# A change to a kernel

A Trainium2 kernel in raw Bass. Each change is traced through the code before it is run; then its result is given, and at the end why.

## The inputs

From the reference program:

~~~python
D_MODEL = 1024
BATCH = 1
SEQ = 512
DEPTH = 2
N_MIXERS = 2
N_HEADS = 8
QK_NOPE_DIM = 128
QK_ROPE_DIM = 64
V_HEAD_DIM = 128
Q_LORA_RANK = 512
KV_LORA_RANK = 256
ROPE_THETA = 10000.0
Q_BLOCK = 128
POOL_WINDOWS = (2, 4, 8, 16)
N_POOL_GROUPS = len(POOL_WINDOWS)
POOL_GROUP_DIM = D_MODEL // N_POOL_GROUPS
D_FF_DENSE = 2688
N_EXPERTS = 8
TOP_K = 2
D_FF_EXPERT = 1344
MOE_BLOCK = 256
RMS_EPS = 1e-6
N_MLA_LAYERS = (DEPTH + 1) // 2
N_POOL_LAYERS = DEPTH // 2
kernel_name = "hybrid_mla_pool_moe_decoder"
_drawn_inputs = setup_inputs
def setup_inputs(seed: int = 0) -> dict:
    key = jax.random.key(seed)
    ks = iter(jax.random.split(key, 32))
    def w(shape, fan_in):
        return jax.random.normal(next(ks), shape, jnp.float32) * (fan_in ** -0.5)
    def gain(shape):
        return 1.0 + 0.05 * jax.random.normal(next(ks), shape, jnp.float32)
    LA, LB = N_MLA_LAYERS, N_POOL_LAYERS
    x = jax.random.normal(next(ks), (BATCH, SEQ, D_MODEL), jnp.float32)
    positions = (jnp.arange(SEQ, dtype=jnp.int32)[None, :]
                 + jax.random.randint(next(ks), (BATCH, 1), 0, 1024, dtype=jnp.int32))
    return {
        "x": x,
        "positions": positions,
        "attn_norm": gain((DEPTH, D_MODEL)),
        "ffn_norm": gain((DEPTH, D_MODEL)),
        "mla_w_down": w((LA, D_MODEL, Q_LORA_RANK + KV_LORA_RANK + QK_ROPE_DIM), D_MODEL),
        "mla_q_norm": gain((LA, Q_LORA_RANK)),
        "mla_w_uq": w((LA, Q_LORA_RANK, N_HEADS * (QK_NOPE_DIM + QK_ROPE_DIM)), Q_LORA_RANK),
        "mla_kv_norm": gain((LA, KV_LORA_RANK)),
        "mla_w_ukv": w((LA, KV_LORA_RANK, N_HEADS * (QK_NOPE_DIM + V_HEAD_DIM)), KV_LORA_RANK),
        "mla_w_o": w((LA, N_HEADS * V_HEAD_DIM, D_MODEL), N_HEADS * V_HEAD_DIM),
        "pool_w": w((LB, N_POOL_GROUPS, POOL_GROUP_DIM, POOL_GROUP_DIM), POOL_GROUP_DIM),
        "pool_scale": gain((LB, D_MODEL)),
        "ffn_w_gate": w((LA, D_MODEL, D_FF_DENSE), D_MODEL),
        "ffn_w_up": w((LA, D_MODEL, D_FF_DENSE), D_MODEL),
        "ffn_w_down": w((LA, D_FF_DENSE, D_MODEL), D_FF_DENSE),
        "moe_router": w((LB, D_MODEL, N_EXPERTS), D_MODEL),
        "moe_w_gate": w((LB, N_EXPERTS, D_MODEL, D_FF_EXPERT), D_MODEL),
        "moe_w_up": w((LB, N_EXPERTS, D_MODEL, D_FF_EXPERT), D_MODEL),
        "moe_w_down": w((LB, N_EXPERTS, D_FF_EXPERT, D_MODEL), D_FF_EXPERT),
        "final_norm": gain((D_MODEL,)),
    }
def setup_inputs(seed=0):
    import zlib
    import numpy as np
    out = dict(_drawn_inputs(seed))
    spreads = {}
    factors = {'mla_q_norm': 2.741}
    for name, (base, spread) in spreads.items():
        noise = np.random.default_rng([zlib.crc32(name.encode()), seed]).standard_normal(out[name].shape)
        drawn = base * np.exp(spread * noise) if base else spread * noise
        out[name] = __import__('jax').numpy.asarray(drawn.astype(out[name].dtype))
    for name, factor in factors.items():
        out[name] = (out[name] * factor).astype(out[name].dtype)
    return out
~~~

## The kernel

This version passes the check below. Parts that the changes do not touch are left out, as marked.

~~~python
from contextlib import ExitStack
import concourse.bass as bass
import numpy as np
from concourse import mybir
F32 = mybir.dt.float32
F32R = mybir.dt.float32r
BF16 = mybir.dt.bfloat16
I32 = mybir.dt.int32
ACT = mybir.ActivationFunctionType
ALU = mybir.AluOpType
AX = mybir.AxisListType
P = 128
# ... lines 13 to 18 left out
ROPE = 64
VD = 128
QR = 512
KVR = 256
DOWN = QR + KVR + ROPE
# ... lines 24 to 28 left out
FE = 1344
FEF = FE // P
FTAIL = FE - FEF * P
# ... lines 32 to 38 left out
C = 144
CH = C // 2
NARROW = 128
JMAX = E + 2 * S // (C + 1) + 1
# ... lines 43 to 45 left out
YPIECES = 2 * (FI - 2)
YZERO = -(-(JMAX - E) * C // YPIECES)
# ... lines 48 to 52 left out
NU = 18
RAWS = 9
HIS = 6
# ... lines 56 to 61 left out
UNIT = 1024
# ... lines 63 to 65 left out
class plan_weights:
    def __init__(self):
        self.at = {}
# ... lines 69 to 82 left out
        for _ in range(3):
            for _ in range((FEF - 2) // 2):
                add("step", (None,) * 6, range(6))
            add("tail", (None,) * 8, (0, 1, 6, 7, 2, 3, 4, 5), twice=(1,))
        last, uses, seen = {}, [0] * STAGES, {}
# ... lines 88 to 92 left out
        for place, times in seen.items():
# ... lines 94 to 98 left out
            if place[0] == "tail":
# ... lines 100 to 113 left out
def trunk(nc, a, out):
    plan = plan_weights()
    with ExitStack() as ctx:
        base = {}
        def sb(name, shape, dt=F32):
            t = ctx.enter_context(nc.sbuf_tensor(name, shape, dt))
            base[name] = nc.sbuf_base - 4 * int(np.prod(shape[1:]))
            return t
        def over(name, shape, host, at=0, dt=F32R):
            return nc.alloc_sbuf_tensor_at(name, shape, dt, offset=base[host] + 4 * at)
        def sem(name):
            return ctx.enter_context(nc.semaphore(name))
        bank = [ctx.enter_context(nc.psum_tensor(f"bank{b}", [P, 512], F32)) for b in range(8)]
        w_hi = sb("w_hi", [P, SLOTS, UNIT], F32R)
        w_lo = sb("w_lo", [P, SLOTS, UNIT], F32R)
        stage_own = sb("stage_own", [P, STAGES_OWN, UNIT])
        big_hi = sb("big_hi", [P, 8 * S], F32R)
        big_lo = sb("big_lo", [P, 8 * S], F32R)
        act_hi_mem = sb("act_hi_mem", [P, 6 * S], F32R)
        act_lo_mem = sb("act_lo_mem", [P, 6 * S], F32R)
        h = sb("h", [P, T, D])
        scratch = sb("scratch", [P, 9216])
        cos_t = sb("cos_t", [P, T, ROPE])
        sin_t = sb("sin_t", [P, T, ROPE])
        ident = sb("ident", [P, P])
        ident_b = sb("ident_b", [P, P], BF16)
# ... lines 140 to 146 stand in the diff
        qr_now = sb("qr_now", [P, S])
        router = sb("router", [P, KD, E])
        eps_t = sb("eps_t", [P, 1])
        warm = sb("warm", [P, 1])
        sumsq = sb("sumsq", [P, 24])
        rms = sb("rms", [P, 24])
        neg_max = sb("neg_max", [P, 8])
        row_sum = sb("row_sum", [P, 8])
        row_inv = sb("row_inv", [P, 8])
        picked = sb("picked", [P, T, E], BF16)
        gate0 = sb("gate0", [P, T])
        gate1 = sb("gate1", [P, T])
        dest = sb("dest", [P, 2 * T], I32)
        table = sb("table", [1, 32], I32)
        from_y = sb("from_y", [P, 2 * T], I32)
        gate_y = sb("gate_y", [P, 2 * T])
        spare_b = sb("spare_b", [P, T], BF16)
        slot_vals = sb("slot_vals", [P, T, 8])
        slot_info = sb("slot_info", [P, 8])
        slot_at = sb("slot_at", [P, 4], I32)
        posi = sb("posi", [P, T], I32)
        iota_e = sb("iota_e", [P, E])
        iota_j = sb("iota_j", [1, NJ])
        qn_hi, qn_lo, kn_hi, kn_lo = (over(name, [P, 2, S], "h", 2 * S * n)
                                      for n, name in enumerate(("qn_hi", "qn_lo", "kn_hi", "kn_lo")))
        q2 = over("q2", [P, 2, S], "big_hi", 6 * S)
        rotated = [over(f"rotated{t}", [P, H, 2, ROPE], "scratch", at) for t, at in enumerate((0, 1024, 3072, 4096))]
        kr_hi = over("kr_hi", [P, S], "krT")
        kr_lo = over("kr_lo", [P, S], "qr_now")
        raw_home = [("w_lo", 2 * UNIT * n) for n in range(4)] + [("big_lo", 2 * UNIT * n) for n in range(2)] + [
            ("stage_own", 2 * UNIT * n) for n in (1, 2, 0)]
        hi_home = [("w_hi", 2 * UNIT * n) for n in range(4)] + [("big_hi", 2 * UNIT * n) for n in range(2)]
        u_raw = [over(f"u_raw{n}", [P, 2 * UNIT], host, at, F32) for n, (host, at) in enumerate(raw_home)]
        u_lo = [over(f"u_lo{n}", [P, 2 * UNIT], host, at) for n, (host, at) in enumerate(raw_home)]
        u_hi = [over(f"u_hi{n}", [P, 2 * UNIT], host, at) for n, (host, at) in enumerate(hi_home)]
        nx_hi = over("nx_hi", [P, KD, P], "act_hi_mem")
        nx_lo = over("nx_lo", [P, KD, P], "act_lo_mem")
        na_hi = [over(f"na_hi{n}", [P, 4, P], "act_hi_mem", 1024 + 512 * n) for n in range(2)]
        na_lo = [over(f"na_lo{n}", [P, 4, P], "act_lo_mem", 1024 + 512 * n) for n in range(2)]
        na_silu = over("na_silu", [P, 512], "act_hi_mem", 2048, F32)
        na_nat = over("na_nat", [P, 512], "act_hi_mem", 2560, F32)
        n_y = over("n_y", [P, D], "act_lo_mem", 2048, F32)
        slot_of = over("slot_of", [P, T, P], "act_hi_mem", 2048, F32)
        late = over("late", [P, 16 * T], "act_lo_mem", 2048, F32)
        gain_last = over("gain_last", [P, D], "krT", 0, F32)
        hnT_hi, hnT_lo = (m[:, :].rearrange("p (k s) -> p k s", k=8) for m in (big_hi, big_lo))
        oT_hi, oT_lo, zT_hi, zT_lo = hnT_hi, hnT_lo, hnT_hi, hnT_lo
        cqT_hi, cqT_lo = (m[:, 0:4 * S].rearrange("p (k s) -> p k s", k=4) for m in (act_hi_mem, act_lo_mem))
        ckvT_hi, ckvT_lo = (m[:, 4 * S:6 * S].rearrange("p (k s) -> p k s", k=2) for m in (act_hi_mem, act_lo_mem))
        f_hi, f_lo = (m[:, 0:FG * S].rearrange("p (k s) -> p k s", k=FG) for m in (act_hi_mem, act_lo_mem))
        def view(at, n, k=None):
            v = scratch[:, at:at + n]
            return v if k is None else v.rearrange("p (k n) -> p k n", k=k)
        xn = view(0, T * D, T)
        zero_rows = scratch[:, 0:D]
        cn = view(5120, 1792, 2)
        krope_tmp = view(6912, 128, 2)
        gain_c = view(7040, QR + KVR)
        freq = view(5120, ROPE // 2)
        posf = view(5152, T)
        angle, turns, folded, over = (view(5184 + P * n, P, T) for n in range(4))
# ... lines 208 to 243 left out
        def n_landings(u, n):
            s, at = u % RAWS, u % NU
            each = n_dmas(s) + n_dmas(s + RAWS)
            return (n + u // NU) * (16 * each) + 16 * (n_dmas(s) + (n_dmas(at) if at >= RAWS else 0))
        def n_size(u):
            at = u % NU
            if at == NU - 1:
                return FTAIL, UNIT
# ... lines 252 to 355 left out
        n_landed = [sem(f"n_landed{s}") for s in range(RAWS)]
        n_hi = sem("n_hi")
        n_lo = sem("n_lo")
        n_used = sem("n_used")
        n_silu = sem("n_silu")
        n_prod = sem("n_prod")
        n_turned = sem("n_turned")
        n_act_hi = sem("n_act_hi")
# ... lines 364 to 397 left out
        def _(sp):
            def load(name, j, pieces, i=0, job=0):
                back = plan.back(name, j)
                if name in ("step", "tail"):
# ... lines 402 to 413 left out
            def rows(name, k):
# ... lines 415 to 417 left out
            for k in range(4):
                rows("down", k)
            x_in(1)
            for k in range(4, 6):
                rows("down", k)
            x_in(2)
            x_in(3)
            for k in range(6, 8):
                rows("down", k)
# ... lines 427 to 434 left out
            for k in range(8):
                rows("wo", k)
# ... lines 437 to 460 left out
            def expert_job(job, final=False):
# ... lines 462 to 479 left out
                load("tail", 0, lambda st: [(st, down_rows((FEF - 2) * P))], 0, job)
                load("tail", 1, lambda st: [(cols(st, 8, P)[:, :, q * FTAIL:(q + 1) * FTAIL],
                                             expert_cols(w, e, FEF, FTAIL)) for q, w in enumerate((m_gate, m_up))], 0, job)
                sp.wait_ge(scattered, 16 * 2 * T)
                sp.wait_ge(xT_done, 1)
                load("tail", 2, lambda st: [(st, down_rows((FEF - 1) * P))], 0, job)
                load("tail", 3, lambda st: [(st[0:FTAIL, :], down_rows(FEF * P, FTAIL))], 0, job)
                if not final:
                    for j, (w, f) in enumerate(((m_gate, 0), (m_up, 0), (m_gate, 1), (m_up, 1))):
                        load("tail", 4 + j, lambda st: [(cols(st, 8, P), expert_cols(w, e_next, f))], 0, job)
# ... lines 490 to 494 left out
            def unit(u, e, n):
                at = u % NU
                if 6 <= u < RAWS:
                    name, j, i = (("step", 3, 3), ("step", 5, 3), ("tail", 1, 0))[u - 6]
                    sp.wait_ge(expert_used, plan.unit(name, j, i, before_last) + (1 + AHEAD - plan.split))
                sp.wait_ge(n_used, n * NU + (u + 1))
                raw, sem_ = u_raw[u % RAWS], n_landed[u % RAWS]
                for f in range(3):
# ... lines 503 to 509 left out
                    elif at == NU - 1 and f == 2:
                        sp.dma_start(raw[0:FTAIL, 0:D], m_down[bass.ds(e, 1), FEF * P:FE, :].rearrange("o p n -> p (o n)")
# ... lines 512 to 521 left out
            for u in range(RAWS):
                unit(u, e_first, 0)
            with sp.Fori(0, narrow) as n:
# ... lines 525 to 527 left out
                for u in range(RAWS, NU + RAWS):
# ... lines 529 to 531 left out
            for u in range(RAWS, NU):
                unit(u, e, narrow)
            for t in range(T):
                sp.wait_ge(out_ready, t + 1)
                sp.dma_start(out[0, t * P:(t + 1) * P, :], h[:, t, :]).then_inc(out_stored, 16)
            sp.wait_ge(out_stored, 16 * T)
        @block.gpsimd
        def _(pool):
            steps = [0]
            def link(ins):
                steps[0] += 1
                ins.then_inc(pool_step, 1)
                pool.wait_ge(pool_step, steps[0])
            g = nc.gpsimd
            g.memset(eps_t[:, :], EPS).then_inc(eps_ready, 1)
            g.memset(ident[:, :], 0.0)
            link(g.memset(ident_b[:, :], 0.0))
            for m in (ident, ident_b):
                last = g.affine_select(out=m[:, :], in_=m[:, :], compare_op=ALU.not_equal, fill=1.0, base=0,
# ... lines 551 to 557 stand in the diff
                            pattern=[[-1, P]], channel_multiplier=1)
            g.affine_select(out=before_b[:, :], in_=before_b[:, :], compare_op=ALU.is_ge, fill=0.0, base=-1,
                            pattern=[[1, P]], channel_multiplier=-1).then_inc(consts_ready, 1)
            pool.dma_start(gain_c[:, 0:QR], a["mla_q_norm"].partition_broadcast(P).rearrange("p o d -> p (o d)")
                           ).then_inc(gainc_landed, 16)
            pool.dma_start(gain_c[:, QR:], a["mla_kv_norm"].partition_broadcast(P).rearrange("p o d -> p (o d)")
                           ).then_inc(gainc_landed, 16)
            pool.dma_start(router[:, :, :], a["moe_router"][0].rearrange("(k p) e -> p k e", p=P),
                           allow_slow_non_contiguous=True).then_inc(router_landed, 16)
            g.iota(iota_e[:, :], [[1, E]], base=0, channel_multiplier=0, allow_small_or_imprecise_dtypes=True
                   ).then_inc(iotas_ready, 1)
            g.iota(slot_vals[:, :, :], [[P, T], [0, 8]], base=0, channel_multiplier=1, allow_small_or_imprecise_dtypes=True
                   ).then_inc(iotas_ready, 1)
            g.iota(iota_j[:, :], [[1, NJ]], base=0, channel_multiplier=0, allow_small_or_imprecise_dtypes=True
                   ).then_inc(iotas_ready, 1)
            for n, w in enumerate(WINDOWS):
                g.memset(band[:, n, :], 1.0 / w)
# ... lines 575 to 581 left out
            for n, w in enumerate(WINDOWS):
# ... lines 583 to 587 left out
                link(g.tensor_tensor(band[:, n, 0:P], band[:, n, 0:P], ident[:, :], ALU.subtract))
                link(g.tensor_tensor(band0[:, n, :], band0[:, n, :], ident[:, 0:WMAX], ALU.subtract))
# ... lines 590 to 605 left out
            for i in range(FI):
# ... lines 607 to 613 left out
                if i < E - 1:
                    at = (i + 1) * C + P if i else (E - 1) * C
                    rows = min(C - P if i else P, JMAX * C - YPIECES * YZERO - at)
                    pool.dma_start(ybuf[at:at + rows, :], zero_rows[0:rows, :]).then_inc(zero_stored, 16)
# ... lines 618 to 684 left out
        def _(act):
# ... lines 686 to 691 left out
            def split(name, j, i=0, job=0, n=UNIT, parts=P):
                st, sl = plan.stage(name, j), plan.slot(name, j, i)
                act.wait_ge(landed[st], plan.landed(name, j, i, job))
                s.copy(w_hi[0:parts, sl, 0:n], stage(st)[0:parts, 0:n]).then_inc(weight_hi, 1)
# ... lines 696 to 698 left out
            def norm_hi(q, t, banks=(0, 1)):
                act.wait_ge(xnT_done, q + 1)
                for b in range(2):
                    last = s.copy(hnT_hi[:, 4 * b:4 * b + 4, t * P:(t + 1) * P],
# ... lines 703 to 724 left out
            def c_hi(t):
                act.wait_ge(cT_done, t + 1)
                tok = slice(t * P, (t + 1) * P)
                s.copy(cqT_hi[:, :, tok], bank[2][:, :].rearrange("p (k n) -> p k n", k=4))
                s.copy(kr_hi[:, tok], bank[3][:, 2 * P:3 * P])
                s.copy(ckvT_hi[:, :, tok], bank[3][:, 0:2 * P].rearrange("p (k n) -> p k n", k=2)).then_inc(cT_hi, 1)
# ... lines 731 to 760 left out
            def k_out(pair, hd):
                act.wait_ge(k_done, 2 * pair + (hd + 1))
                s.copy(kn_hi[:, hd, :], bank[5][:, :]).then_inc(k_hi, 1)
            def q2_out(pair, hd):
                act.wait_ge(q2_done, 2 * pair + (hd + 1))
                s.copy(q2[:, hd, :], bank[4][:, :]).then_inc(q2_ready, 1)
# ... lines 767 to 785 left out
            def attention(pair, more, between):
# ... lines 787 to 794 left out
                def turned(hd):
                    act.wait_ge(pT_done, pair * 2 + hd + 1)
                    s.copy(probsT[:, 0:512], bank[0][:, :])
                    s.copy(probsT[:, 896:1280], bank[2][:, 0:384]).then_inc(pT_act, 1)
                def head_out(hd):
                    act.wait_ge(pv_done, pair * 2 + hd + 1)
                    s.copy(oT_hi[:, bass.ds(pair * 2 + hd, 1), :], bank[3][:, :].unsqueeze(1)).then_inc(o_hi, 1)
# ... lines 802 to 848 left out
            def ffn_act(i, j):
# ... lines 850 to 852 left out
                s.copy(f_hi[:, j, :], f_act[:, j % 2, :]).then_inc(act_hi, 1)
# ... lines 854 to 872 left out
            for d in range(KD):
                act.wait_ge(z_done, d + 1)
                s.copy(zT_hi[:, d, :], bank[d][:, :]).then_inc(z_hi, 1)
            def rows_T(t):
                act.wait_ge(xnT_done, 2 * T + t + 1)
                s.copy(xnT[t % 2][:, 0:4, :], bank[6][:, :].rearrange("p (k n) -> p k n", k=4)).then_inc(xnT_hi, 1)
# ... lines 879 to 890 left out
            def unit_hi(u, n):
                rows, size = n_size(u)
                act.wait_ge(n_landed[u % RAWS], n_landings(u, n))
                act.wait_ge(n_used, n * NU + (u + RAWS - HIS + 1))
                s.copy(u_hi[u % HIS][0:rows, 0:size], u_raw[u % RAWS][0:rows, 0:size]).then_inc(n_hi, 1)
            def expert_job(job, final=False):
# ... lines 897 to 907 left out
                s.activation(e_silu[0:FTAIL, 0, :], bank[0][0:FTAIL, 0:C], ACT.Silu)
                s.copy(e_up[0:FTAIL, :], bank[0][FTAIL:P, 0:C]).then_inc(silu_ready, 1)
                if final:
                    act.wait_ge(xT_done, job + 2)
                    for b, k0, k1 in ((1, 0, 3), (7, 3, 6), (3, 6, 8)):
                        last = s.copy(nx_hi[:, k0:k1, :],
# ... lines 914 to 918 left out
                for b, k0, k1 in ((4, 0, 3), (5, 3, 6), (6, 6, 8)):
                    last = s.copy(yT[:, k0:k1, :], bank[b][:, 0:(k1 - k0) * C].rearrange("p (k n) -> p k n", n=C))
# ... lines 921 to 925 left out
                for b in range(2):
                    last = s.copy(yn[:, 0, b * 512:b * 512 + 512], bank[4 + b][0:CH, :])
                last.then_inc(n_y_left if final else y_ready, 1)
            with act.Fori(0, before_last) as job:
                expert_job(job)
            expert_job(before_last, final=True)
            unit_hi(3, 0)
            unit_hi(4, 0)
            act.dma_start(gain_last[:, :], gains["final"].partition_broadcast(P).rearrange("p o d -> p (o d)")
                          ).then_inc(final_landed, 16)
            narrow = act.value_load(table[0:1, NJ + 2:NJ + 3], min_val=1, max_val=JMAX)
            def narrow_job(n, final=False):
                used = n * NU + RAWS
                def silu(f):
                    act.wait_ge(n_used, used + GU_END[f])
                    act.wait_ge(n_prod, n * 3 + (f + 1))
                    s.activation(na_silu[:, 0:NCOL[f]], bank[2 * (f % 2)][:, 0:NCOL[f]], ACT.Silu).then_inc(n_silu, 1)
                def act_hi_out(f):
                    act.wait_ge(n_turned, n * 3 + (f + 1))
# ... lines 945 to 952 stand in the diff
                for u in (9, 10):
                    unit_hi(u, n)
                act_hi_out(0)
                for u in (11, 12):
                    unit_hi(u, n)
                silu(1)
                for u in (13, 14, 15):
                    unit_hi(u, n)
                act_hi_out(1)
                for u in (16, 17):
                    unit_hi(u, n)
                if final:
                    silu(2)
                    s.activation(warm[:, 0:1], eps_t[:, 0:1], ACT.Sqrt)
                    act_hi_out(2)
                    return
                unit_hi(18, n)
                silu(2)
                act.wait_ge(n_x_turned, n + 1)
                for b in range(2):
                    last = s.copy(nx_hi[:, 4 * b:4 * b + 4, :], bank[2 + b][:, :].rearrange("p (k n) -> p k n", k=4))
# ... lines 974 to 980 left out
                s.copy(n_y[:, 0:512], bank[4][:, :]).then_inc(n_y_left, 1)
# ... lines 982 to 996 left out
        def _(pe):
            t_ = nc.tensor
            def mm3(dst, st_hi, st_lo, mv_hi, mv_lo, start, stop, check=False):
                t_.matmul(dst, st_lo, mv_hi, start=start, stop=False, skip_group_check=check)
                t_.matmul(dst, st_hi, mv_lo, start=False, stop=False, skip_group_check=check)
                return t_.matmul(dst, st_hi, mv_hi, start=False, stop=stop, skip_group_check=check)
# ... lines 1003 to 1005 left out
            def transposes(src, banks):
                for k in range(8):
                    last = t_.transpose(bank[banks[k // 4]][:, k % 4 * P:k % 4 * P + P], src[:, k * P:(k + 1) * P], ident[:, :])
# ... lines 1009 to 1017 left out
            def down(t, between=None):
# ... lines 1019 to 1022 left out
                def part(k, half):
                    lo, hi = ((0, QR), (QR, DOWN))[half]
                    sl = weights("down", k)
                    return mm3(bank[b + half][:, 0:hi - lo], hnT_hi[:, k, tok(t)], hnT_lo[:, k, tok(t)],
                               w_hi[:, sl, lo:hi], w_lo[:, sl, lo:hi], k == 0, k == KD - 1)
                for k in range(KD):
                    if k == 6 and between:
                        between()
                    for half in range(2):
                        last = part(k, half)
# ... lines 1033 to 1036 left out
            def latents_T(t):
# ... lines 1038 to 1040 left out
                for k in range(7):
                    last = t_.transpose(bank[2 + k // 4][:, k % 4 * P:k % 4 * P + P], cn[:, t % 2, k * P:(k + 1) * P],
                                        ident[:, :])
# ... lines 1044 to 1062 left out
            def q2_T(pair, hd):
                pe.wait_ge(q_lo, 2 * pair + hd + 1)
                for t in range(T):
                    both = rotated[t][:, pair * 2 + hd].rearrange("p two n -> p (two n)").bitcast(F32)
                    last = t_.transpose(bank[4][:, tok(t)], both, ident[:, :])
# ... lines 1068 to 1116 left out
            def attention(pair, filler):
                def scores(hd):
                    pe.wait_ge(k_lo, pair * 2 + hd + 1)
                    pe.wait_ge(q2_ready, pair * 2 + hd + 1)
                    for qb in range(T):
# ... lines 1122 to 1126 left out
                        for kr in (kr_lo, kr_hi):
                            t_.matmul(dst[:, 0:n], q2[:, hd, tok(qb)], kr[:, 0:n], start=False, stop=False)
                        t_.matmul(dst[:, tok(qb)], ident_b[:, :], causal[:, :], start=False, stop=True
                                  ).then_inc(scores_done, 1)
                def turn(hd):
                    for qb in range(T):
                        pe.wait_ge(probs_ready, pair * 8 + 4 * hd + qb + 1)
                        at = qb * (qb + 1) // 2 * P
                        for kb in range(qb + 1):
                            col = (qb - kb) * P + (256 if kb == 3 else 0)
                            last = t_.transpose(bank[min(kb, 2)][:, col:col + P],
                                                probs[:, hd, at + kb * P:at + kb * P + P], ident[:, :])
                    last.then_inc(pT_done, 1)
                def head_out(hd):
# ... lines 1141 to 1143 left out
                    for kb, at in enumerate((0, 512, 896, 1152)):
                        last = t_.matmul(bank[3][:, kb * P:S], v_nat[:, kb, hd * VD:(hd + 1) * VD],
# ... lines 1146 to 1170 left out
            def wo_part(t, k):
                sl = weights("wo", k)
                for half in range(2):
                    at = slice(512 * half, 512 * half + 512)
                    last = mm3(bank[4 + 2 * (t % 2) + half][:, :], oT_hi[:, k, tok(t)], oT_lo[:, k, tok(t)],
# ... lines 1176 to 1207 left out
            def first_tile():
                for lo, hi in ((0, S - P), (S - P, S)):
                    if lo:
                        pe.wait_ge(xnT_lo, 2 * T)
                    for q in range(2):
                        sl = weights("ffn", q)
                        if lo == 0:
# ... lines 1215 to 1218 left out
                        for k in range(KD):
                            last = mm3(bank[q][:, lo:hi], w_hi[:, sl, k * P:(k + 1) * P], w_lo[:, sl, k * P:(k + 1) * P],
                                       hnT_hi[:, k, lo:hi], hnT_lo[:, k, lo:hi], k == 0 and lo == 0, k == KD - 1 and hi == S,
                                       check=True)
                return last
            def ffn(i, first=False):
# ... lines 1225 to 1235 left out
                def down_tile(t, j, half):
                    at = slice(512 * half, 512 * half + 512)
# ... lines 1238 to 1256 left out
            for t, d in [(t, d) for half in range(2) for t in range(2) for d in range(4 * half, 4 * half + 4)] + [
# ... lines 1258 to 1264 left out
                last = t_.matmul(bank[d][:, t * P:t * P + n], xn[:, t, d * P:(d + 1) * P], bands,
# ... lines 1266 to 1284 left out
            def logits(t):
                pe.wait_ge(xnT_hi, 2 * T + t + 1)
                pe.wait_ge(xnT_lo, 2 * T + t + 1)
                for k in range(KD):
                    last = t_.matmul(bank[2][0:E, tok(t)], router[:, k, :], xnT[t % 2][:, k, :], start=k == 0, stop=k == KD - 1)
# ... lines 1290 to 1308 left out
            for t in range(T):
                last = t_.transpose(bank[2][:, t * E:(t + 1) * E], logitsT[:, tok(t)], ident[0:E, 0:E])
            last.then_inc(logits_done, 1)
            pe.wait_ge(chosen, 1)
            for t in range(T):
                for c in range(t + 1):
                    last = t_.matmul(bank[5][:, t * E:(t + 1) * E], (before_b if c == t else ones_b)[:, :], picked[:, c, :],
                                     start=c == 0, stop=c == t)
            for c in range(T):
                last = t_.matmul(bank[5][:, T * E:(T + 1) * E], ones_b[:, :], picked[:, c, :], start=c == 0, stop=c == T - 1)
            last.then_inc(rank_done, 1)
            x_banks = ((1, 0), (7, 3), (3, 6))
            def first_x():
                pe.wait_ge(sel_ready, 1)
                for k in range(KD):
                    b, k0 = x_banks[k // 3]
                    at = (k - k0) * C
                    for t in range(T):
                        last = t_.matmul(bank[b][:, at:at + C], xn[:, t, k * P:(k + 1) * P], chosen_x[:, t, :],
                                         start=t == 0, stop=t == T - 1)
                last.then_inc(xT_done, 1)
            def x_T(at):
                pe.wait_ge(xg_landed, at * 16 - 16)
                for k in range(KD):
                    b, k0 = x_banks[k // 3]
                    for q in range(2):
                        col = (k - k0) * C + q * CH
                        last = t_.transpose(bank[b][:, col:col + CH], xg[:, q, k * P:(k + 1) * P], ident[0:CH, 0:CH])
# ... lines 1337 to 1341 left out
            def columns(dst, w, n=C):
                for k in range(KD):
                    last = t_.matmul(dst[:, 0:n], w[:, k * P:(k + 1) * P], xT[:, k, 0:n], start=k == 0, stop=k == KD - 1)
# ... lines 1345 to 1348 left out
            def down_tile(name, j, par, prod, i, job, n, first=False, final=False):
                pe.wait_ge(prod_ready, prod)
                w = landed_unit(name, j, i, job)
                parts = FTAIL if final else P
                for k in range(KD):
                    col = k % 3 * C
                    last = t_.matmul(bank[4 + k // 3][:, col:col + n], w[0:parts, k * P:(k + 1) * P], e_act[0:parts, par, 0:n],
# ... lines 1356 to 1358 left out
            pe.sem_inc(n_used, RAWS)
            first_x()
            pe.wait_ge(spare_ready, 1)
            for t in range(T):
                for c in range(t + 1):
                    t_.matmul(bank[5][:, t:t + 1], (before_b if c == t else ones_b)[:, :], spare_b[:, c:c + 1],
                              start=c == 0, stop=c == t)
            for c in range(T):
                last = t_.matmul(bank[5][:, T:T + 1], ones_b[:, :], spare_b[:, c:c + 1], start=c == 0, stop=c == T - 1)
# ... lines 1368 to 1374 left out
            def expert_job(job, final=False):
# ... lines 1376 to 1391 left out
                down_tile("tail", 0, 0, acts + FEF - 1, 0, job, n)
                columns(bank[0], landed_unit("tail", 1, 0, job), n)
                pe.wait_ge(prod_ready, acts + FEF)
                x_T(job + 2)
                down_tile("tail", 2, 1, acts + FEF, 0, job, n)
                down_tile("tail", 3, 0, acts + MACTS, 0, job, n, final=True)
                if not final:
                    pe.wait_ge(xT_ready, job + 2)
                    columns(bank[0], landed_unit("tail", 4, 0, job), n)
                    for q in range(2):
                        landed_unit("tail", 6 + q, 0, job)
                else:
                    pe.wait_ge(slots_ready, 1)
                    for t in range(T):
                        last = t_.matmul(bank[2][:, 0:6], slot_of[:, t, :], slot_vals[:, t, 0:6], start=t == 0, stop=t == T - 1)
# ... lines 1407 to 1409 left out
                for q in range(2):
                    for k in range(KD):
                        last = t_.transpose(bank[4 + 2 * q + k // 4][0:CH, k % 4 * P:k % 4 * P + P], yT[:, k, q * CH:(q + 1) * CH],
                                            ident[:, :])
                last.then_inc(y_nat_done, 1)
                if not final:
                    columns(bank[1], landed_unit("tail", 5, 0, job), n)
            with pe.Fori(0, before_last) as job:
                expert_job(job)
            expert_job(before_last, final=True)
            narrow = pe.value_load(table[0:1, NJ + 2:NJ + 3], min_val=1, max_val=JMAX)
            def narrow_job(n, final=False):
                def gate_and_up(f, j):
                    u, w = GU_AT[f] + j, NCOL[f]
                    pe.wait_ge(n_lo, n * NU + (u + 1))
                    hi, lo = (m[:, 0:4 * w].rearrange("p (q k n) -> p q k n", q=2, k=2) for m in (u_hi[u % HIS], u_lo[u % RAWS]))
                    for kk in range(2):
                        k = 2 * j + kk
                        for q in range(2):
                            last = mm3(bank[2 * (f % 2) + q][:, 0:w], nx_hi[:, k, :], nx_lo[:, k, :], hi[:, q, kk, :], lo[:, q, kk, :],
                                       k == 0, k == KD - 1)
                    last.then_inc(n_used, 1)
                def turn(f):
                    pe.wait_ge(n_prod, n * 3 + (f + 2))
                    if f:
# ... lines 1435 to 1444 stand in the diff
                    pe.wait_ge(n_lo, n * NU + (u + 1))
                    tail = u == NU - 1
                    rows = FTAIL if tail else P
                    for c in range(1 if tail else 2):
# ... lines 1449 to 1454 stand in the diff
                def x_turn():
                    pe.wait_ge(n_x_landed, n * 16 + 16)
                    pe.wait_ge(n_prod, n * 3 + 3)
                    for k in range(KD):
                        last = t_.transpose(bank[2 + k // 4][:, k % 4 * P:k % 4 * P + P], n_x[:, k * P:(k + 1) * P], ident[:, :])
                    last.then_inc(n_x_turned, 1)
                pe.wait_ge(n_x_lo, n + 1)
                for j in range(4):
                    gate_and_up(0, j)
                for j in range(4):
                    if j == 2:
                        turn(0)
                    gate_and_up(1, j)
                pe.wait_ge(n_act_lo, n * 3 + 1)
                pe.wait_ge(n_y_left, n + 1)
                for j in range(2):
                    down_pair(0, j)
                gate_and_up(2, 0)
# ... lines 1473 to 1489 left out
        def _(dve):
# ... lines 1491 to 1496 left out
            def split(name, j, i=0, job=0, n=UNIT, parts=P):
                st, sl = plan.stage(name, j), plan.slot(name, j, i)
                dve.wait_ge(weight_hi, plan.unit(name, j, i, job) + 1)
                v.tensor_tensor(w_lo[0:parts, sl, 0:n], stage(st)[0:parts, 0:n], w_hi[0:parts, sl, 0:n],
                                ALU.subtract).then_inc(weight_lo, 1)
# ... lines 1502 to 1511 left out
            def norm_lo(q, t, banks=(0, 1)):
                dve.wait_ge(xnT_hi, q + 1)
                for b in range(2):
                    at = (slice(None), slice(4 * b, 4 * b + 4), slice(t * P, (t + 1) * P))
                    last = v.tensor_tensor(hnT_lo[at], bank[banks[b]][:, :].rearrange("p (k n) -> p k n", k=4), hnT_hi[at],
                                           ALU.subtract)
                last.then_inc(xnT_lo, 1)
            def product(out_, tmp, q, heads, t):
                n = len(range(*t.indices(T)))
                shape = [P, n, heads, ROPE]
                half = [P, n, heads, ROPE // 2]
                v.tensor_tensor(out_, q, cos_t[:, t, :].unsqueeze(2).broadcast_to(shape), ALU.mult)
                v.tensor_tensor(tmp[..., 0:32], q[..., 32:64], sin_t[:, t, 0:32].unsqueeze(2).broadcast_to(half), ALU.mult)
                link(v.tensor_tensor(tmp[..., 32:64], q[..., 0:32], sin_t[:, t, 32:64].unsqueeze(2).broadcast_to(half),
# ... lines 1526 to 1542 left out
            def latents_lo(t):
                dve.wait_ge(cT_hi, t + 1)
                tok = slice(t * P, (t + 1) * P)
                v.tensor_tensor(cqT_lo[:, :, tok], bank[2][:, :].rearrange("p (k n) -> p k n", k=4), cqT_hi[:, :, tok],
                                ALU.subtract)
                v.tensor_tensor(kr_lo[:, tok], bank[3][:, 2 * P:3 * P], kr_hi[:, tok], ALU.subtract)
                v.tensor_tensor(ckvT_lo[:, :, tok], bank[3][:, 0:2 * P].rearrange("p (k n) -> p k n", k=2),
                                ckvT_hi[:, :, tok], ALU.subtract).then_inc(cT_lo, 1)
# ... lines 1551 to 1556 left out
            link(v.tensor_scalar(turns, turns, ROUND, None, ALU.subtract))
# ... lines 1558 to 1560 left out
            link(v.tensor_scalar(over, angle, np.pi / 2, 2 * np.pi, ALU.is_gt, ALU.mult))
            link(v.scalar_tensor_tensor(folded, angle, np.pi / 2, over, ALU.add, ALU.subtract))
            v.tensor_scalar(trig_arg[:, 0], angle, PI_IN, -PI_IN, ALU.min, ALU.max)
            v.tensor_scalar(trig_arg[:, 1], folded, PI_IN, -PI_IN, ALU.min, ALU.max)
            link(v.tensor_scalar(over, angle, -1.0, None, ALU.mult))
            v.tensor_scalar(trig_arg[:, 2], over, PI_IN, -PI_IN, ALU.min, ALU.max).then_inc(trig_ready, 1)
# ... lines 1567 to 1596 left out
            def rotate_lo(t):
                dve.wait_ge(rope_hi, t + 1)
                v.scalar_tensor_tensor(rotated[t][:, :, 1, :], turned[t % 2].rearrange("p (h n) -> p h n", h=H), SCALE,
                                       rotated[t][:, :, 0, :], ALU.mult, ALU.subtract).then_inc(rope_ready, 1)
            def q_out(pair, hd):
                dve.wait_ge(q_hi, 2 * pair + (hd + 1))
                v.scalar_tensor_tensor(qn_lo[:, hd, :], bank[4][:, :], SCALE, qn_hi[:, hd, :], ALU.mult, ALU.subtract
                                       ).then_inc(q_lo, 1)
            def k_out(pair, hd):
                dve.wait_ge(k_hi, 2 * pair + (hd + 1))
                v.tensor_tensor(kn_lo[:, hd, :], bank[5][:, :], kn_hi[:, hd, :], ALU.subtract).then_inc(k_lo, 1)
# ... lines 1608 to 1635 left out
            def attention(pair, more, between):
# ... lines 1637 to 1659 left out
                def head_out(hd):
                    dve.wait_ge(o_hi, pair * 2 + hd + 1)
                    at = bass.ds(pair * 2 + hd, 1)
                    v.tensor_tensor(oT_lo[:, at, :], bank[3][:, :].unsqueeze(1), oT_hi[:, at, :],
                                    ALU.subtract).then_inc(o_lo, 1)
# ... lines 1665 to 1693 left out
            def add_attention(t):
# ... lines 1695 to 1699 left out
                for half in range(2):
                    at = slice(512 * half, 512 * half + 512)
                    last = v.tensor_tensor(h[:, t, at], bank[4 + 2 * (t % 2) + half][:, :], h[:, t, at], ALU.add)
# ... lines 1703 to 1715 left out
            def ffn_act(i, j):
# ... lines 1717 to 1721 left out
                v.tensor_tensor(f_lo[:, j, :], f_act[:, j % 2, :], f_hi[:, j, :], ALU.subtract).then_inc(act_lo, 1)
# ... lines 1723 to 1729 left out
            def ffn(i, following, scaling=None, final=False):
# ... lines 1731 to 1737 left out
                for half in range(2):
                    following(half)
                    at = slice(512 * half, 512 * half + 512)
                    for t in range(T):
                        dve.wait_ge(ffn_done, i * 8 + 4 * half + t + 1)
                        v.tensor_tensor(h[:, t, at], bank[4 + t][:, :], h[:, t, at], ALU.add).then_inc(h_ffn, 1)
                        if final and half and t:
                            norm_rows(2 * T + t - 1, t - 1)
            with dve.Fori(0, FI - 1) as i:
                ffn(i, lambda half: [split("ffn", 2 * half + j, i + 1) for j in range(2)])
            ffn(FI - 1, lambda half: split("pool", half), pool_scale, final=True)
            norm_rows(3 * T - 1, T - 1)
            for d in range(KD):
                dve.wait_ge(z_hi, d + 1)
                v.tensor_tensor(zT_lo[:, d, :], bank[d][:, :], zT_hi[:, d, :], ALU.subtract).then_inc(z_lo, 1)
# ... lines 1753 to 1755 left out
            def add_mix(t):
                dve.wait_ge(mix_done, t + 1)
                for half in range(2):
                    at = slice(512 * half, 512 * half + 512)
                    last = v.tensor_tensor(h[:, t, at], bank[(0, 2, 4, 0)[t] + half][:, :], h[:, t, at], ALU.add)
# ... lines 1761 to 1804 left out
            link(v.tensor_tensor(gate1[:, :], best[2], best[0], ALU.subtract))
# ... lines 1806 to 1826 left out
            link(v.tensor_tensor(runs[:, E:], start_of, runs[:, 0:E], ALU.subtract))
# ... lines 1828 to 1831 left out
            link(v.tensor_tensor(starts, ends, runs, ALU.subtract))
            link(v.tensor_tensor(start_of, starts[:, 0:E], starts[:, E:], ALU.subtract))
# ... lines 1834 to 1849 left out
            v.scalar_tensor_tensor(row[:, NJ + 2:NJ + 3], row[:, 0:1], -1.0, ends[0:1, E - 1:E], ALU.add, ALU.subtract)
# ... lines 1851 to 1862 left out
            link(v.tensor_scalar(rel, place_f, base_of, None, ALU.subtract))
# ... lines 1864 to 1882 left out
            link(v.tensor_tensor(moved, near[:, T:2 * T], near[:, 0:T], ALU.subtract))
# ... lines 1884 to 1886 left out
            link(v.tensor_tensor(own, first_in, gate1[:, :], ALU.mult))
            v.tensor_tensor(slot_vals[:, :, 3], own, gate_y[:, 0:T], ALU.add)
            v.tensor_tensor(slot_vals[:, :, 4], gate_y[:, T:2 * T], first_out, ALU.mult)
            v.tensor_tensor(other, second_in, gate1[:, :], ALU.mult)
            link(v.tensor_tensor(slot, first_in, gate0[:, :], ALU.mult))
            v.tensor_tensor(slot_vals[:, :, 5], slot, other, ALU.add)
            link(v.tensor_tensor(rel, rel, in_last, ALU.mult))
            link(v.tensor_tensor(at_last, rel[:, 0:T], rel[:, T:2 * T], ALU.add))
            dve.wait_ge(spare_ranked, 1)
            link(v.tensor_scalar(full, bank[5][:, T:T + 1], -1.0, float(S), ALU.mult, ALU.add))
            link(v.tensor_scalar(slot, bank[5][:, 0:T], full, None, ALU.add))
            link(v.tensor_tensor(slot, slot, spare, ALU.mult))
            link(v.tensor_tensor(slot, slot, at_last, ALU.add))
            for t in range(T):
                last = v.tensor_scalar(slot_of[:, t, :], iota_c[:, 0:P], slot[:, t:t + 1], None, ALU.is_equal)
            last.then_inc(slots_ready, 1)
            before_last = dve.value_load(table[0:1, NJ + 3:NJ + 4], min_val=1, max_val=JMAX - 1)
# ... lines 1904 to 1911 stand in the diff
                    v.tensor_tensor(e_act[:, par, :], e_silu[:, par, :], bank[2 * par + 1][:, 0:C], ALU.mult
                                    ).then_inc(prod_ready, 1)
                with dve.Fori(0, FEF // 2) as i:
                    for q in range(2):
                        product(i * 2 + q, q)
                dve.wait_ge(silu_ready, job * MACTS + (FT + MACTS))
                v.tensor_tensor(e_act[0:FTAIL, 0, :], e_silu[0:FTAIL, 0, :], e_up[0:FTAIL, :], ALU.mult
                                ).then_inc(prod_ready, 1)
                if final:
                    dve.wait_ge(n_x_hi, 1)
                    for b, k0, k1 in ((1, 0, 3), (7, 3, 6), (3, 6, 8)):
                        last = v.tensor_tensor(nx_lo[:, k0:k1, :],
                                               bank[b][:, 0:(k1 - k0) * C].rearrange("p (k n) -> p k n", n=C)[:, :, 0:P],
                                               nx_hi[:, k0:k1, :], ALU.subtract)
                    last.then_inc(n_x_lo, 1)
                    unit_lo(0, 0)
                    unit_lo(1, 0)
# ... lines 1929 to 1941 left out
            dve.sem_inc(n_prod, 1)
            expert_job(before_last, final=True)
            unit_lo(2, 0)
            unit_lo(3, 0)
            narrow = dve.value_load(table[0:1, NJ + 2:NJ + 3], min_val=1, max_val=JMAX)
            def add_y(t):
                dve.wait_ge(y_gathered[t], 32)
                for k in range(2):
                    add = v.scalar_tensor_tensor(h[:, t, :], y_in[:, (2 * t + k) % 6, :], gate_y[:, k * T + t:k * T + t + 1],
                                                 h[:, t, :], ALU.mult, ALU.add)
                    if k == 0:
                        link(add)
                    else:
                        add.then_inc(h_final, 1)
            def add_slots():
                dve.wait_ge(slot_landed, 48)
                for n, rows in enumerate((slot_a, slot_b)):
                    link(v.scalar_tensor_tensor(slot_h, rows, slot_info[:, n:n + 1], slot_h, ALU.mult, ALU.add))
            def narrow_job(n, final=False):
                def product(f):
                    dve.wait_ge(n_silu, n * 3 + (f + 1))
# ... lines 1963 to 1969 stand in the diff
                        v.tensor_tensor(na_lo[f][:, :, :], bank[6][:, :].rearrange("p (c n) -> p c n", c=4), na_hi[f][:, :, :],
                                        ALU.subtract).then_inc(n_act_lo, 1)
# ... lines 1972 to 1978 stand in the diff
                product(0)
                for u in (8, 9):
                    unit_lo(u, n)
                act_lo_out(0)
                for u in (10, 11):
                    unit_lo(u, n)
                product(1)
                if final:
                    for t in range(T):
                        unit_lo(12 + t, n)
                        if t == 2:
                            act_lo_out(1)
                        add_y(t)
                    unit_lo(16, n)
                    unit_lo(17, n)
                    product(2)
                    add_slots()
                    act_lo_out(2)
# ... lines 1997 to 2004 left out
                for b in range(2):
                    last = v.tensor_tensor(nx_lo[:, 4 * b:4 * b + 4, :], bank[2 + b][:, :].rearrange("p (k n) -> p k n", k=4),
                                           nx_hi[:, 4 * b:4 * b + 4, :], ALU.subtract)
# ... lines 2008 to 2012 left out
                dve.wait_ge(n_used, n * NU + (RAWS + NU))
# ... lines 2014 to 2026 left out
            dve.wait_ge(n_used, narrow * NU + (RAWS + NU))
            for half in range(2):
                at = slice(512 * half, 512 * half + 512)
                v.scalar_tensor_tensor(slot_y[:, at], bank[4 + half][:, :], slot_info[:, 2:3], slot_h[:, at], ALU.mult, ALU.add
# ... lines 2031 to 2051 left out
~~~

## The check

Each version is built for the chip and then run in the instruction-level simulator with its race detector on. The run must end, and the outputs must be finite and agree with the reference within bounds. A version can fail by a data race, a semaphore race, a deadlock, NaN or inf, wrong values, a read of memory that it has not written, or a refusal by the build. The simulator fills memory that was never written with NaN and refuses most reads of bytes that still belong to an earlier tile.

## Change 1, to the kernel above

~~~diff
--- before.py
+++ after.py
@@ -140,7 +140,7 @@
         causal = sb("causal", [P, P], BF16)
         ones_b = sb("ones_b", [P, P], BF16)
         before_b = sb("before_b", [P, P], BF16)
-        zeros = sb("zeros", [P, P])
+        na_edge_lo = sb("na_edge_lo", [P, P], F32R)
         band = sb("band", [P, 4, P + WMAX])
         band0 = sb("band0", [P, 4, WMAX])
         krT = sb("krT", [P, S])
@@ -551,7 +551,7 @@
                                        pattern=[[-1, P]], channel_multiplier=1)
             last.then_inc(consts_ready, 1)
             g.memset(causal[:, :], 0.0)
-            g.memset(zeros[:, :], 0.0)
+            g.memset(na_edge_lo[:, :].bitcast(F32), 0.0)
             g.memset(ones_b[:, :], 1.0)
             link(g.memset(before_b[:, :], 1.0))
             g.affine_select(out=causal[:, :], in_=causal[:, :], compare_op=ALU.is_ge, fill=NEG, base=0,
@@ -945,8 +945,7 @@
                     if f < 2:
                         s.copy(na_hi[f][:, :, :], bank[6][:, :].rearrange("p (c n) -> p c n", c=4)).then_inc(n_act_hi, 1)
                     else:
-                        s.copy(na_hi[0][:, 0:2, :], bank[6][:, 0:2 * P].rearrange("p (c n) -> p c n", c=2))
-                        s.copy(na_hi[0][0:FTAIL, 2, :], bank[6][0:FTAIL, 2 * P:3 * P]).then_inc(n_act_hi, 1)
+                        s.copy(na_hi[0][:, 0:3, :], bank[6][:, 0:3 * P].rearrange("p (c n) -> p c n", c=3)).then_inc(n_act_hi, 1)
                 for u in (5, 6, 7, 8):
                     unit_hi(u, n)
                 silu(0)
@@ -1435,10 +1434,8 @@
                         pe.wait_ge(n_act_lo, n * 3 + f)
                     else:
                         pe.wait_ge(n_y_right, n + 1)
-                    for c in range(4 if f < 2 else 2):
+                    for c in range(4 if f < 2 else 3):
                         last = t_.transpose(bank[6][:, c * P:(c + 1) * P], na_nat[:, c * P:(c + 1) * P], ident[:, :])
-                    if f == 2:
-                        last = t_.transpose(bank[6][0:FTAIL, 2 * P:3 * P], na_nat[:, 2 * P:2 * P + FTAIL], ident[:, :])
                     last.then_inc(n_turned, 1)
                 def down_pair(f, j):
                     u = DN_AT[f] + j
@@ -1449,6 +1446,10 @@
                         hi, lo = (m[f % 2][0:rows, 2 * j + c, :] for m in (na_hi, na_lo))
                         for half in range(2):
                             at = slice(c * D + 512 * half, c * D + 512 * half + 512)
+                            if tail:
+                                t_.matmul(bank[4 + half][:, :], na_edge_lo[:, :], u_hi[u % HIS][:, at], start=False, stop=False)
+                                last = t_.matmul(bank[4 + half][:, :], na_hi[0][:, 2, :], u_hi[u % HIS][:, at], start=False, stop=True)
+                                continue
                             last = mm3(bank[4 + half][:, :], hi, lo, u_hi[u % HIS][0:rows, at], u_lo[u % RAWS][0:rows, at],
                                        f == 0 and j == 0 and c == 0, tail)
                     last.then_inc(n_used, 1)
@@ -1904,8 +1905,8 @@
             def unit_lo(u, n):
                 rows, size = n_size(u)
                 dve.wait_ge(n_hi, n * NU + (u + 1))
-                v.tensor_tensor(u_lo[u % RAWS][0:rows, 0:size], u_raw[u % RAWS][0:rows, 0:size], u_hi[u % HIS][0:rows, 0:size],
-                                ALU.subtract).then_inc(n_lo, 1)
+                lo = u_hi[u % HIS][FTAIL:2 * FTAIL, 0:size] if rows == FTAIL else u_lo[u % RAWS][0:rows, 0:size]
+                v.tensor_tensor(lo, u_raw[u % RAWS][0:rows, 0:size], u_hi[u % HIS][0:rows, 0:size], ALU.subtract).then_inc(n_lo, 1)
             def expert_job(job, final=False):
                 def product(f, par):
                     dve.wait_ge(silu_ready, job * MACTS + f + (FT + 1))
@@ -1963,7 +1964,10 @@
                     w = NCOL[f]
                     if f:
                         dve.wait_ge(n_turned, n * 3 + f)
-                    v.tensor_tensor(na_nat[:, 0:w], na_silu[:, 0:w], bank[2 * (f % 2) + 1][:, 0:w], ALU.mult).then_inc(n_prod, 1)
+                    up = bank[2 * (f % 2) + 1]
+                    if f == 2:
+                        v.tensor_tensor(na_nat[:, w:w + FTAIL], na_silu[:, w - FTAIL:w], up[:, w - FTAIL:w], ALU.mult)
+                    v.tensor_tensor(na_nat[:, 0:w], na_silu[:, 0:w], up[:, 0:w], ALU.mult).then_inc(n_prod, 1)
                 def act_lo_out(f):
                     dve.wait_ge(n_act_hi, n * 3 + (f + 1))
                     if f < 2:
@@ -1972,7 +1976,7 @@
                     else:
                         v.tensor_tensor(na_lo[0][:, 0:2, :], bank[6][:, 0:2 * P].rearrange("p (c n) -> p c n", c=2),
                                         na_hi[0][:, 0:2, :], ALU.subtract)
-                        v.tensor_tensor(na_lo[0][0:FTAIL, 2, :], bank[6][0:FTAIL, 2 * P:3 * P], na_hi[0][0:FTAIL, 2, :],
+                        v.tensor_tensor(na_edge_lo[0:FTAIL, :], bank[6][0:FTAIL, 2 * P:3 * P], na_hi[0][0:FTAIL, 2, :],
                                         ALU.subtract).then_inc(n_act_lo, 1)
                 for u in (4, 5, 6, 7):
                     unit_lo(u, n)
~~~

### Trace

1. The hunks, in order.
 - `zeros` [P, P] F32 becomes `na_edge_lo` [P, P] F32R, the same bytes.
 - The Pool memset now clears `na_edge_lo` through `.bitcast(F32)`.
 - ACT `act_hi_out(2)`: one copy of three chunks of bank 6 into `na_hi[0][:, 0:3, :]`.
 - PE `turn(2)`: three full 128-column transposes into bank 6, no 64-row one.
 - PE `down_pair` tail: two K=128 matmuls per half into banks 4 and 5, instead of three K=64 ones.
 - DVE `unit_lo`: for the tail unit the low part goes to partitions 64 to 127 of `u_hi`.
 - DVE `product(2)`: an added multiply into `na_nat[:, w:w+FTAIL]`.
 - DVE `act_lo_out(2)`: the tail low part goes to `na_edge_lo[0:FTAIL]`.

2. Constants. `FEF = 1344 // 128 = 10`, `FTAIL = 1344 - 1280 = 64`, so `2 * FTAIL = 128`. Columns split as 512, 512 and 320 over f = 0, 1, 2, so `w` is 320 for f = 2. The tail is unit 17: raw slot 17 % 9 = 8, high slot 17 % 6 = 5. Only `at == NU - 1` is seen to return `FTAIL` rows, and the tail load `raw[0:FTAIL, 0:D]` agrees with it.

3. Algebra. `product(2)` writes `na_nat` columns 0:320 and a second copy of 256:320 at 320:384. Chunk 2 is columns 256:384, so its transpose holds the 64 tail rows on partitions 0 to 63 and again on 64 to 127. `na_hi[0][:, 2, :]` is then the high activation twice. `u_hi[5]` holds W_hi on 0 to 63 and W_lo on 64 to 127. The second matmul gives a_hi·W_hi + a_hi·W_lo. The first gives a_lo·W_hi plus zero rows times finite W_lo. These are the same three products as `mm3`, so the values agree.

4. Does the added product stay in bounds and ordered? `na_nat` is [P, 512], at 2560 to 3072 of `act_hi_mem`, whose width is 6·512 = 3072; column 384 fits. It follows `dve.wait_ge(n_turned, n * 3 + f)`, so for f = 2 the transposes of f = 1 have read `na_nat`. Its inputs are covered by `dve.wait_ge(n_silu, n * 3 + (f + 1))`, and each instruction has one PSUM input. The inc sits on the second multiply; the Trainium skill's page on PSUM calls the VectorE queue strict FIFO, and neither multiply reads the other's output. PE waits `n_prod >= n * 3 + 4`, which this second multiply reaches, given the one extra `dve.sem_inc(n_prod, 1)`. ACT's next overwrite of `na_silu` waits on the same semaphore. This place closes.

5. Bank 6 in `turn(2)`: the wait `n_act_lo >= n * 3 + 2` puts the new transposes after DVE's last read of the f = 1 result. Partitions 64 to 127 of chunk 2 are now written by the third transpose, and `n_turned` is on it. ACT then reads 384 columns, all freshly written. Source and destination of the copy are both [128, 3, 128].

6. `na_hi[0][:, 2, :]` on partitions 64 to 127 still holds f = 0 data until that copy. Could `down_pair(0, 1)` still be reading it? Those matmuls are printed before `gate_and_up(2, 0)`, whose result is needed for `product(2)` and thus for `turn(2)`. PE matmuls complete in program order, so `n_turned` comes after them. `na_lo[0][:, 2, :]` is no longer refreshed, but the tail branch never uses `lo`; the name is only bound. It closes.

7. `unit_lo(17)` writes `u_hi[5][64:128, 0:1024]`. Who last read that place? Unit 11, also 11 % 6 = 5. `unit_hi(17, n)` waits `n_used >= n * 18 + 17 + 9 - 6 + 1 = n * 18 + 21`. With PE's opening `sem_inc(n_used, RAWS)` of 9, that means 12 units of job n have been used, so unit 11 is finished. DVE's `n_hi >= n * 18 + 18` then carries the order on.

8. The next overwrite of slot 5 is unit 5 of job n + 1, which waits `(n + 1) * 18 + 9`. Less 9, all 18 units of job n are used, and the tail's last matmul carries `n_used`. PE starts the tail after `n_lo >= n * 18 + 18`, so W_lo is in place. Raw slot 8 is now only read; its next DMA belongs to unit 26 and waits for `n_used` at (unit index + 1), that is, unit 17 used. That also lies after DVE's read. No wait changed its count.

9. Operand legality there. Both SBUF inputs start at partition 0, so the quadrant hang described on the Trainium skill's VectorE page does not apply. The output starts at partition 64 with 64 partitions, [64, 1024] like the inputs. Output and the `u_hi` input share a tensor but no partition. The output type is F32R, as `u_lo` was.

10. `na_edge_lo` rows 64 to 127 are written only by Pool's memset at the start. It is issued before the link and before the `affine_select` that increments `consts_ready`. The GpSimd queue is FIFO, but cores may run apart across instructions. A semaphore on a later full-128-partition instruction needs all eight cores, and each core takes instructions in turn, so the earlier memset is covered. The PE-side wait on `consts_ready` is in lines left out; PE needs `ident`, which the same semaphore announces, but the printed lines do not show the count. Long before the narrow jobs, later Pool work also feeds PE through semaphores.

11. Rows 0 to 63 are rewritten by `act_lo_out(2)` after `n_act_hi`, which follows `n_turned` of this job's f = 2. PE's previous tail precedes that transpose in program order, so there is no overwrite before use. The printed body does not show PE's `n_act_lo` wait for f = 2, which stands in 1473 to 1489; its count need not move, since one increment is still made, on the instruction writing `na_edge_lo`.

12. Accumulation: banks 4 and 5 start at f = 0, j = 0, c = 0; the tail uses `start=False` and ends with `stop=True` on the last matmul of each half, as `mm3(..., tail)` did. `continue` leaves `last` set for `n_used`. Stationary [128, 128], moving [128, 512] and output [128, 512] agree.

13. Build questions. Is `zeros` named elsewhere? No printed line does so. Is an F32 memset into an F32R matmul operand accepted? Zero is the same in both, and `bitcast(F32)` is used elsewhere on an F32R view; whether the builder demands that each writer of such an operand round to F32R is not shown, and the Trainium skill does not say. This stays the one open point.

14. Weighing: no race, stale read or wrong product appears. The riskiest new access is W_lo written into `u_hi[5][64:128]`, closed by `act.wait_ge(n_used, n * NU + (u + RAWS - HIS + 1))` through `n_hi`. The remaining doubt is a build refusal over the bitcast memset. The forecast is a pass.

Verdict before the run: it passes the check (chance of passing: 82 in 100).

### Result

The version passed the check. It also gave the right result on a Trainium2 chip.

## Why change 1 passed

A near version read memory that it had not written, or went out of bounds:

~~~text
RuntimeError: Attempt to read data for sbuf tensor na_edge_lo_90 (id: 90) accessed memory that's potentially conflicting with
  - zeros (line 119, 
~~~

From that version to this one:

~~~diff
--- before.py
+++ after.py
@@ -141,5 +141,5 @@
         ones_b = sb("ones_b", [P, P], BF16)
         before_b = sb("before_b", [P, P], BF16)
-        zeros = sb("zeros", [P, P])
+        na_edge_lo = sb("na_edge_lo", [P, P], F32R)
         band = sb("band", [P, 4, P + WMAX])
         band0 = sb("band0", [P, 4, WMAX])
@@ -184,5 +184,4 @@
         na_hi = [over(f"na_hi{n}", [P, 4, P], "act_hi_mem", 1024 + 512 * n) for n in range(2)]
         na_lo = [over(f"na_lo{n}", [P, 4, P], "act_lo_mem", 1024 + 512 * n) for n in range(2)]
-        na_edge_lo = over("na_edge_lo", [P, P], "zeros")
         na_silu = over("na_silu", [P, 512], "act_hi_mem", 2048, F32)
         na_nat = over("na_nat", [P, 512], "act_hi_mem", 2560, F32)
@@ -553,5 +552,5 @@
             last.then_inc(consts_ready, 1)
             g.memset(causal[:, :], 0.0)
-            g.memset(zeros[:, :], 0.0)
+            g.memset(na_edge_lo[:, :].bitcast(F32), 0.0)
             g.memset(ones_b[:, :], 1.0)
             link(g.memset(before_b[:, :], 1.0))
~~~

The tail now multiplies with K=128, `na_edge_lo[:, :]` against `u_hi[u % HIS][:, at]`, so PE reads all 128 partitions of `na_edge_lo`. `act_lo_out(2)` writes only `na_edge_lo[0:FTAIL, :]`, 64 rows. Partitions 64 to 127 meet W_lo in the second half of `u_hi` and must be zero, and nothing in the narrow jobs writes them. Their only printed writer is `g.memset(na_edge_lo[:, :].bitcast(F32), 0.0)`; `bitcast` keeps the tensor and its name.

In the near version the same bytes were cleared by `g.memset(zeros[:, :], 0.0)`, while `na_edge_lo` was `over("na_edge_lo", [P, P], "zeros")`, a second tensor at the same offset. The message names a read of `na_edge_lo_90` that conflicts with `zeros`: the only read of `na_edge_lo` in the change is the tail matmul's stationary read, whose upper 64 rows were last written as `zeros`. The message does not name the reading instruction. The deciding rule, taken from the check and the message, is that most reads, the tail matmul's stationary read among them, may not touch bytes that still belong to another tensor. The bytes would have been zero either way; the near version on a chip is not run.

The other new halves are written before use: `unit_lo` puts W_lo in `u_hi[u % HIS][FTAIL:2 * FTAIL, 0:size]`, and PE waits `n_lo` at `n * NU + (u + 1)`.

The trace in hindsight. The forecast was right. Step 10 decided it: rows 64 to 127 of `na_edge_lo` come only from the Pool memset. It did not say that the tensor's name matters to the checker, and its closing step ranked W_lo in `u_hi` as the riskiest access instead. Recounted, 17 + 9 - 6 + 1 = 21 and 21 - 9 = 12 units used hold, as do columns 320:384 and the 18 units in step 8. Step 10 rested on PE's unseen `consts_ready` wait, and step 11 on an unseen `n_act_lo` wait; the simulator run found no race at either. Step 13's doubt over an F32 memset into an F32R operand is settled for the build: it was accepted.

To carry over. When a matmul is widened to read rows that a per-job write leaves alone, find the write that fills those rows and check that it goes through the same tensor as the read: a memset through an overlaid tensor's other name does not count for this simulator.
